# A change to a kernel

A Trainium2 kernel in raw Bass. Each change is traced through the code before it is run; then its result is given, and at the end why.

## The inputs

From the reference program:

~~~python
D_MODEL = 1024
BATCH = 1
SEQ = 1024
DEPTH = 1
DEC_BATCH = 1
DEC_SEQ = 64
PAST_LEN = 1024
CHUNK = 64
NORM_EPS = 1e-6
LOG_FLOOR = 1e-30
HG_HEADS = 4
HG_DK = 128
HG_DV = 128
HG_KW = HG_HEADS * HG_DK
HG_W = HG_HEADS * HG_DV
GLA_HEADS = 4
GLA_DK = 64
GLA_DV = 128
GLA_KW = GLA_HEADS * GLA_DK
GLA_W = GLA_HEADS * GLA_DV
GLA_GATE_RANK = 16
GLA_GATE_NORM = 16.0
IN_SPLITS = (HG_KW, HG_KW, HG_W, HG_W, GLA_KW, GLA_KW, GLA_W, GLA_W, GLA_GATE_RANK, D_MODEL, D_MODEL)
IN_COLS = sum(IN_SPLITS)
N_GROUPS = 4
EXPERTS_PER_GROUP = 8
N_EXPERTS = N_GROUPS * EXPERTS_PER_GROUP
TOPK_IN_GROUP = 2
D_EXPERT = 512
MOE_BLOCK = 128
kernel_name = 'hybrid_hgrn2_gla_hmoe_stream_step'
_drawn_inputs = setup_inputs
def setup_inputs(seed: int = 0) -> dict:
    key = jax.random.key(seed)
    ks = jax.random.split(key, 32)
    f32 = jnp.float32
    def nrm(k, shape, scale):
        return jax.random.normal(k, shape, f32) * scale
    D = D_MODEL
    return {
        'x_prompt': nrm(ks[0], (BATCH, SEQ, D), 1.0),
        'x_sample': nrm(ks[1], (DEC_BATCH, DEC_SEQ, D), 1.0),
        'c_prompt': nrm(ks[2], (BATCH, D), 1.0),
        'c_sample': nrm(ks[3], (DEC_BATCH, D), 1.0),
        'state_hgrn': nrm(ks[4], (DEPTH, DEC_BATCH, HG_HEADS, HG_DK, HG_DV), 0.5),
        'state_gla': nrm(ks[5], (DEPTH, DEC_BATCH, GLA_HEADS, GLA_DK, GLA_DV), 2.0),
        'w_ada': nrm(ks[6], (DEPTH, D, 6 * D), 0.5 * D ** -0.5),
        'b_ada': nrm(ks[7], (DEPTH, 6 * D), 0.02),
        'norm_mix': 1.0 + nrm(ks[8], (DEPTH, D), 0.02),
        'norm_ffn': 1.0 + nrm(ks[9], (DEPTH, D), 0.02),
        'w_in': nrm(ks[10], (DEPTH, D, IN_COLS), D ** -0.5),
        'hg_lb': nrm(ks[11], (DEPTH, HG_KW), 0.5),
        'hg_onorm': 1.0 + nrm(ks[12], (DEPTH, HG_DV), 0.02),
        'w_gk2': nrm(ks[13], (DEPTH, GLA_GATE_RANK, GLA_KW), GLA_GATE_RANK ** -0.5),
        'b_gk': nrm(ks[14], (DEPTH, GLA_KW), 0.1),
        'gla_onorm': 1.0 + nrm(ks[15], (DEPTH, GLA_DV), 0.02),
        'w_br_a': nrm(ks[16], (DEPTH, HG_W, D), HG_W ** -0.5),
        'w_br_b': nrm(ks[17], (DEPTH, GLA_W, D), GLA_W ** -0.5),
        'w_out': nrm(ks[18], (DEPTH, D, D), D ** -0.5),
        'w_rg': nrm(ks[19], (DEPTH, D, N_GROUPS), D ** -0.5),
        'b_rg': nrm(ks[20], (DEPTH, N_GROUPS), 0.01),
        'w_re': nrm(ks[21], (DEPTH, D, N_EXPERTS), D ** -0.5),
        'b_re': nrm(ks[22], (DEPTH, N_EXPERTS), 0.01),
        'w_e_gate': nrm(ks[23], (DEPTH, N_EXPERTS, D, D_EXPERT), D ** -0.5),
        'w_e_up': nrm(ks[24], (DEPTH, N_EXPERTS, D, D_EXPERT), D ** -0.5),
        'w_e_down': nrm(ks[25], (DEPTH, N_EXPERTS, D_EXPERT, D), D_EXPERT ** -0.5),
        'norm_final': 1.0 + nrm(ks[26], (D,), 0.02),
    }
def setup_inputs(seed=0):
    import zlib
    import numpy as np
    out = dict(_drawn_inputs(seed))
    spreads = {}
    factors = {'state_hgrn': 8.0,
     'norm_ffn': 5.388,
     'hg_onorm': 8.0,
     'gla_onorm': 8.0,
     'b_rg': 8.0,
     'b_re': 8.0,
     'norm_final': 2.776}
    for name, (base, spread) in spreads.items():
        noise = np.random.default_rng([zlib.crc32(name.encode()), seed]).standard_normal(out[name].shape)
        drawn = base * np.exp(spread * noise) if base else spread * noise
        out[name] = __import__('jax').numpy.asarray(drawn.astype(out[name].dtype))
    for name, factor in factors.items():
        out[name] = (out[name] * factor).astype(out[name].dtype)
    return out
~~~

## The kernel

This version passes the check below. Parts that the changes do not touch are left out, as marked.

~~~python
from contextlib import ExitStack
from dataclasses import dataclass
from typing import Callable
import numpy as np
import concourse.bass as bass
from concourse import mybir
F32 = mybir.dt.float32
F32R = mybir.dt.float32r
BF16 = mybir.dt.bfloat16
I32 = mybir.dt.int32
U32 = mybir.dt.uint32
ALU = mybir.AluOpType
ACT = mybir.ActivationFunctionType
AX = mybir.AxisListType
P = 128
D = 1024
KD = D // P
# ... lines 18 to 20 left out
NT = T_PROMPT // P
TILES = [(i * P, P) for i in range(NT)] + [(T_PROMPT, T_SAMPLE)]
COLS = [(0, 364), (364, 364), (728, 360)]
# ... lines 24 to 31 left out
HALVES = (64, 32, 16, 8, 4, 2, 1)
# ... lines 33 to 47 left out
class Stage:
# ... lines 49 to 55 left out
    def sb(self, name, shape, dtype=F32, side="left"):
        self.starts[name] = -(-self.nc.sbuf_base // 32) * 32
        return self.ctx.enter_context(self.nc.sbuf_tensor(f"{self.name}_{name}", shape, dtype, side=side))
    def keep_clear(self, start, size):
        at = -(-self.nc.sbuf_base // 32) * 32
        assert at <= start
        self.sb(f"clear{start}", [P, (start + size - at) // 4])
    def over(self, name, other, start, shape, dtype=F32):
        return self.nc.alloc_sbuf_tensor_at(f"{self.name}_{name}", shape, dtype, offset=self.starts[other] + start)
    def psum(self, name, shape, dtype=F32):
        return self.ctx.enter_context(self.nc.psum_tensor(f"{self.name}_psum_{name}", shape, dtype))
    def sem(self, name):
        s = self.nc.alloc_semaphore(f"{self.name}_{name}")
        self.sems.append(s)
        return s
    def soft_sem(self, name):
        s = self.nc.alloc_semaphore(f"{self.name}_{name}")
        self.soft.append(s)
        return s
    def block(self):
# ... lines 76 to 89 left out
class Conditioning:
    loads: Callable
# ... lines 92 to 106 left out
def condition(nc, a, s, h, h_hi, h_lo, ident, eps, spaces):
# ... lines 108 to 114 left out
    w = [s.over(f"ada{j}", "k0", 16384 * i, [P, KD, AC]) for i, j in enumerate((0, 2, 1, 3))]
# ... lines 116 to 124 left out
    c_cols, stat, scale, shift = spaces["c_cols"], spaces["stat"], spaces["scale"], spaces["shift"]
# ... lines 126 to 128 left out
    p_ada = [spaces["p_tok"][:, P:2 * P], spaces["p_u"][:, 0:P]]
    ORDER = [0, 2, 1, 3]
    place = {j: i for i, j in enumerate(ORDER)}
# ... lines 132 to 141 left out
    w_ada = a["w_ada"].rearrange("l (k p) c -> p (l k) c", p=P)
# ... lines 143 to 149 left out
    def load_ada(sp, j):
        sp.dma_start(w[j][:, :, :], w_ada[:, :, j * AC:(j + 1) * AC]).then_inc(ada_in[j], 16)
    def loads(sp):
# ... lines 153 to 180 left out
        c0, n = COLS[c]
# ... lines 182 to 238 left out
    def affine(act, part, blocks=(0, HK)):
        half, c = divmod(part, len(COLS))
# ... lines 241 to 251 left out
        V = nc.vector
# ... lines 253 to 255 left out
        V.scalar_tensor_tensor(out=q[3], in0=q[0], scalar=EPS, in1=q[2], op0=ALU.add, op1=ALU.mult).then_inc(rstd_dve, 1)
        dve.wait_ge(rstd_dve, 3 * i + 1)
        V.scalar_tensor_tensor(out=q[4], in0=q[3], scalar=-0.5, in1=q[2], op0=ALU.mult, op1=ALU.mult).then_inc(rstd_dve, 1)
        dve.wait_ge(rstd_dve, 3 * i + 2)
        V.scalar_tensor_tensor(out=q[5], in0=q[4], scalar=1.5, in1=q[2], op0=ALU.add, op1=ALU.mult).then_inc(rstd_dve, 1)
# ... lines 261 to 270 left out
    def keep_ada(dve, j):
        dve.wait_ge(ada_done, place[j] + 1)
        if j == ORDER[0]:
            dve.wait_ge(bias_in, 64)
        for r in range(4):
            rr = slice(32 * r, 32 * r + 2)
            m = nc.vector.tensor_tensor(mod[rr, j, :], p_ada[place[j] % 2][rr, :], mod[rr, j, :], ALU.add)
        m.then_inc(ada_kept, 1)
    def set_affine(dve, half):
        dve.wait_ge(mod_turned, half + 1)
        ks = slice(half * (KD // 2), (half + 1) * (KD // 2))
# ... lines 282 to 286 left out
    def prepare(dve):
        V = nc.vector
        dve.wait_ge(c_act, 3)
        V.scalar_tensor_tensor(out=c_tmp[:, :], in0=small[0:2 * KD, :], scalar=0.0, in1=c_tmp[:, :],
                               op0=ALU.min, op1=ALU.subtract).then_inc(c_dve, 1)
# ... lines 292 to 294 left out
        V.tensor_copy(c_cols[:, :, :], p_small[:, 0:2 * KD].rearrange("p (g k) -> p k g", g=2)).then_inc(c_ready, 1)
# ... lines 296 to 334 left out
        c0, n = COLS[c]
# ... lines 336 to 338 left out
    def ada(pe, j):
        pe.wait_ge(ada_in[j], 16)
        if place[j] >= 2:
            pe.wait_ge(ada_kept, place[j] - 1)
            pe.wait_ge(affine_ready, 1)
        for k in range(KD):
            for r in range(4):
                m = nc.tensor.matmul(p_ada[place[j] % 2][32 * r:32 * r + 2, :], c_cols[:, k, :],
# ... lines 347 to 375 left out
    return Conditioning(loads=loads, more_loads=more_loads, last_rows=last_rows, full_rows=full_rows, set_up=set_up, round_channels=round_channels, normalise=normalise,
                        prepare=prepare, keep_ada=keep_ada, set_affine=set_affine, low_channels=low_channels,
                        turn_rows=turn_rows, turn=turn, ada=ada, turn_mod=turn_mod, sems=[turned_act, turned_dve, lo_done, sumsq])
def mixers(nc, a, h, h_hi, h_lo, m_hi, m_lo, merged, ident, mod_d, mix_d, gate_d, outs, consts, ahead):
    UNITS = [("gla", 0), ("gla", 1), ("hg", 0), ("hg", 1), ("hg", 2), ("hg", 3)]
    NU, NC = len(UNITS), len(COLS)
    SUB = [2 if kind == "gla" else 1 for kind, _ in UNITS]
    NS = [(NT + 1) * n for n in SUB]
    HG = [kind == "hg" for kind, _ in UNITS]
    NX = [4 if kind == "gla" else 2 for kind, _ in UNITS]
    AX_ = [2 if kind == "gla" else 1 for kind, _ in UNITS]
    def total(per, u):
        return sum(per[:u])
    N_HG = [total([int(x) for x in HG], u) for u in range(NU + 1)]
    J0, H0, G0 = ([total(per, u) for u in range(NU + 1)] for per in (NS, SUB, NX))
    N_GLA = [u - N_HG[u] for u in range(NU + 1)]
    def column(u, name):
# ... lines 393 to 396 left out
        base.update({f"x{n}": GATE_B + n * P + 3 * i * P for n in range(4)})
        return base[name] + i * P
    def first(u):
        return ["z"] if HG[u] else ["logit", "k"]
    def middle(u):
        if HG[u]:
            return ["q", "x0", "g0", "v0"]
        return ["q"] + [f"x{n}" for n in range(AX_[u])] + [f"v{n}" for n in range(SUB[u])] + [f"g{n}" for n in range(SUB[u])]
    def filling(u):
        groups = []
        if u + 1 < NU:
# ... lines 408 to 410 left out
    def filled(u, j):
        groups = filling(u)
        if u + 1 == NU:
            return [g for some in groups[j:j + 1] for g in some]
        now = groups[-(-len(groups) * j // NS[u]):-(-len(groups) * (j + 1) // NS[u])]
        return [g for some in now for g in some]
    order = [((0, name), c) for name in first(0)[::-1] for c in range(NC)]
    for u_ in range(NU):
        order += [((u_, name), c) for name in middle(u_) for c in range(NC)] + [g for some in filling(u_) for g in some]
    loads = [b for b, c in order if c == 0 and b[1] != "logit"]
    place = {g: i for i, g in enumerate(order)}
    load_no = {b: i for i, b in enumerate(loads)}
    def filled_by(u, name):
        of = u if name[0] == "x" else u + 1
        return next(j for j in range(NS[u]) if ((of, name), NC - 1) in filled(u, j))
    masks, eps = consts["masks"], consts["eps"]
    with Stage(nc, "x") as s:
# ... lines 428 to 447 left out
        late_mod = s.sb("late_mod", [P, KD, P])
        spaces = {"c_cols": s.sb("c_cols", [P, KD, 2]), "scale": s.sb("scale", [P, KD, 2]), "shift": s.sb("shift", [P, KD, 2]),
                  "stat": s.sb("stat", [P, 6, NT + 1]), "norm_cols": s.sb("norm_cols", [P, KD])}
        late = [s.over(f"late_{name}", name, 0, [P, 2, 512]) for name in ("v1", "g1", "lr")]
# ... lines 452 to 454 left out
        gates = [(v[1], g[1])] + [(t1, tg) if i % 2 else (x[0], x[1]) for i in range(1, KD)]
        p_proj, p_sc = ahead["p_m"][:, 0:2, :], ahead["p_m"][:, 2:4, :]
        p_diag, p_far = p_sc[:, :, 0:NSB * SB], p_sc[:, :, 512 - P:512]
        p_tok, p_o, p_u = s.psum("tok", [P, 512]), s.psum("o", [P, 2, 512]), s.psum("u", [P, 512])
# ... lines 459 to 461 left out
        proj_done, proj_kept = s.sem("proj_done"), s.sem("proj_kept")
# ... lines 463 to 467 left out
        gate_out = [s.sem(f"gate_out{i}") for i in range(2)]
# ... lines 469 to 471 left out
        o_done, o_kept, u_done, state_ready = s.sem("o_done"), s.sem("o_kept"), s.sem("u_done"), s.sem("state_ready")
        state_zero, state_in, state_out = s.sem("state_zero"), s.sem("state_in"), s.sem("state_out")
        o_sq, ms_done, rstd_ln, rstd_done = s.sem("o_sq"), s.sem("ms_done"), s.sem("rstd_ln"), s.sem("rstd_done")
        o_scaled, o_ready, o_out = s.sem("o_scaled"), s.sem("o_ready"), [s.sem(f"o_out{i}") for i in range(2)]
# ... lines 476 to 482 stand in the diff
        late_in, late_bias, late_done, late_kept, late_out = (
            [s.sem(f"late_in{i}") for i in range(3)], s.sem("late_bias"), s.sem("late_done"), s.sem("late_kept"), s.sem("late_out"))
        consts_in = s.sem("consts_in")
        spaces.update(p_o=p_o, p_sc=p_sc, p_tok=p_tok, p_u=p_u)
        cond = condition(nc, a, s, h, h_hi, h_lo, ident, eps, spaces)
        turned_act, turned_dve, chan_low, squares = cond.sems
        c_cols = spaces["c_cols"]
        block = s.block()
# ... lines 491 to 502 stand in the diff
        NB, LAST, MIX_ROWS = KD // 2, HG_HEADS - 1, [4, 5, 6, 7, 0, 1, 2]
        bank_a, bank_b = [p_sc[:, 0], p_sc[:, 1], p_o[:, 1]], [p_proj[:, 0], p_proj[:, 1], p_o[:, 0]]
        starts = {kind: a[name].rearrange("l b h k v -> (l b h k) v") for kind, name in (("hg", "state_hgrn"), ("gla", "state_gla"))}
        def kept(u, name):
            return (place[(u, name), NC - 1] + 1)
        def own_rows(u):
            return [slice(sub * (P // SUB[u]), (sub + 1) * (P // SUB[u])) for sub in range(SUB[u])]
        def out_landed(u, sub):
# ... lines 511 to 516 stand in the diff
            cond.last_rows(sp)
            cond.more_loads(sp)
            sp.dma_start(lr_w[:, :, :], w_cols[:, :, LR:LR + RANK]).then_inc(lr_in, 16)
# ... lines 520 to 522 left out
            for n, (u, name) in list(enumerate(loads))[1:]:
# ... lines 524 to 527 left out
                if n == 1:
                    sp.dma_start(consts["shapes"], a["shapes"][:, 0:NMASK + P + 4 * (NT + 1)]).then_inc(consts_in, 16)
                    sp.dma_start(consts["onorm_hg"], a["hg_onorm"].rearrange("l v -> v l")).then_inc(consts_in, 16)
# ... lines 531 to 544 stand in the diff
                for half in range(2):
# ... lines 546 to 565 stand in the diff
            gate_rows(1)
            sp.wait_ge(gate_out[1], 16 * (G0[NU] // 2))
            gate_rows(2)
            for i in range(3, KD):
                branch_weights(i)
                sp.wait_ge(piece_done, (i - 1) * NC)
                gate_rows(i)
                if i == 3:
                    sp.wait_ge(o_kept, J0[NU])
                    sp.wait_ge(state_ready, NU * (NT + 1))
                    sp.wait_ge(state_out, 16 * 2 * H0[NU])
# ... lines 577 to 581 left out
            sp.wait_ge(late_out, 64)
        @block.gpsimd
        def _(pool):
# ... lines 585 to 587 left out
            for n in range(len(loads)):
                reach(pool, w_in[n % 2], 16 * (n // 2 + 1))
                if n >= 2:
                    reach(pool, proj_done, place[loads[n - 2], NC - 1] + 1)
# ... lines 592 to 601 left out
            def branch_high(i):
                n = len(loads) + i
                pool.wait_ge(w_in[n % 2], 16 * (len(loads) // 2 + 2 * (i // 2 + 1)))
                if i < 2:
                    pool.wait_ge(proj_done, place[loads[n - 2], NC - 1] + 1)
# ... lines 607 to 611 left out
            for n, row in enumerate(MIX_ROWS):
# ... lines 613 to 616 left out
        @block.tensor
        def _(pe):
            def project(u, name, c):
                c0, n = COLS[c]
                e = place[(u, name), c]
                reach(pe, proj_kept, e - 1)
                if name == "logit":
                    i = UNITS[u][1]
                    nc.tensor.matmul(p_proj[:, e % 2, 0:n], gk2[:, i * P:(i + 1) * P], lr[:, c0:c0 + n],
                                     start=True, stop=True).then_inc(proj_done, 1)
                    return
                i = load_no[u, name]
                if c == 0:
                    reach(pe, w_lo_done, i + 1)
                for k_ in range(KD):
# ... lines 632 to 649 stand in the diff
                nc.tensor.transpose(p_tok[0:n, 0:P], ke[:, t0:t0 + n], ident[:, :])
                for sub in range(SUB[u]):
                    m = nc.tensor.transpose(p_tok[0:n, (1 + sub) * P:(2 + sub) * P], v[sub][:, t0:t0 + n], ident[:, :])
                m.then_inc(tok_turned, 1)
            def scores(u, j):
                i, sub = divmod(j, SUB[u])
                t0, n = TILES[i]
                ch = slice(sub * (P // SUB[u]), (sub + 1) * (P // SUB[u]))
# ... lines 658 to 663 left out
                for i_, l in enumerate([None] + list(range(2, NL))):
                    for b0 in range(0, n, SB):
                        block_pair(p_diag[b0:b0 + SB, j % 2, i_ * SB:(i_ + 1) * SB], l, t0 + b0, t0 + b0, SB)
# ... lines 667 to 672 left out
            def outputs(u, j):
                i, sub = divmod(j, SUB[u])
                t0, n = TILES[i]
                ch = slice(sub * (P // SUB[u]), (sub + 1) * (P // SUB[u]))
                po = p_o[:, j % 2, 0:n]
                vt = tok[:, i % 2, 1 + sub, :]
                if sub == 0:
# ... lines 680 to 682 left out
                    reach(pe, state_ready, u * (NT + 1) + i)
                reach(pe, o_kept, J0[u] + j - 1)
                reach(pe, sc_ready, J0[u] + j + 1)
                if i:
                    nc.tensor.matmul(po, state[:, i % 2 if i < NT else 2, sub, :], qe[:, t0:t0 + n], start=True, stop=False)
# ... lines 688 to 693 stand in the diff
            def mean_square(u, sub, c):
                c0, n = COLS[c]
# ... lines 696 to 698 left out
            def last_square(c):
                c0, n = COLS[c]
                u = NU - 1
# ... lines 702 to 707 stand in the diff
            def branch_product(i, row, c, out, start, stop):
                c0, n = COLS[c]
                slot = (len(loads) + i) % 2
                return split_matmul(nc, out[:, 0:n], (w_hi[:, slot, row, :], w_lo[:, slot, row, :]),
                                    (h_hi[:, row, c0:c0 + n], h_lo[:, row, c0:c0 + n]), start, stop)
            def branch_b(i, c):
                pe.wait_ge(w_lo_done, len(loads) + i + 1)
# ... lines 715 to 718 left out
                else:
                    pe.wait_ge(o_kept, J0[NU])
# ... lines 721 to 725 left out
            def branch_a(i, c, rows):
                if i:
                    pe.wait_ge(a_gated, (i - 1) * NC + c + 1)
                elif c < 2:
                    pe.wait_ge(sc_ready, J0[NU])
# ... lines 731 to 738 left out
            def first_block(half, c):
# ... lines 740 to 746 left out
                if half:
                    m.then_inc(proj_done, 1)
# ... lines 749 to 780 left out
            for c in range(NC):
                pe.wait_ge(lr_kept, c + 1)
                project(0, "logit", c)
            for u in range(NU):
# ... lines 785 to 791 stand in the diff
                            mean_square(u - 1, 0, 2)
                        if u and SUB[u - 1] == 2 and not HG[u] and n_ == 2:
                            mean_square(u - 1, 1, c)
                        if u and SUB[u - 1] == 2 and HG[u] and (n_ == 2 and c > 0 or n_ == 3 and c == 0):
# ... lines 796 to 801 stand in the diff
                turn(u, 0)
                for j in range(NS[u]):
                    if j + 1 < NS[u]:
                        if (j + 1) % SUB[u] == 0:
                            turn(u, (j + 1) // SUB[u])
# ... lines 807 to 812 stand in the diff
            branch_b(0, 0)
            branch_b(0, 1)
# ... lines 815 to 829 left out
            for t, (bank, gated) in enumerate(((p_proj, b_gated), (p_sc, a_gated))):
                pe.wait_ge(gated, (KD - 1) * NC + 2)
                for half in range(2):
                    cols = slice(512 * half, 512 * half + 512)
                    split_matmul(nc, bank[:, half, :], (m_hi[:, 0, t * P:(t + 1) * P], m_lo[:, 0, t * P:(t + 1) * P]),
                                 (ahead["first"][0][:, 0, cols], ahead["first"][0][:, 1, cols]), True, False)
        @block.scalar
        def _(act):
            nc.scalar.preload_act_table_set("natural_log_exp_and_others")
            def keep(u, name, c):
                c0, n = COLS[c]
                e = place[(u, name), c]
                if name[0] == "x" and c == 0:
                    xi = G0[u] + int(name[1])
                    reach(act, gate_out[xi % 2], 16 * (xi // 2))
                if name[0] == "v" and c == 0:
                    reach(act, o_out[int(name[1])], out_landed(u, int(name[1])))
                if name[0] == "g" and c == 0 and u:
                    reach(act, o_ready, H0[u - 1] + 1 if name == "g0" else H0[u])
                reach(act, proj_done, e + 1)
                bank = p_sc[:, 0] if (u, name, c) == (0, "k", 2) else p_proj[:, e % 2]
                dst = {"z": k[u % 2], "k": k[u % 2], "q": q, "logit": b, "v0": v[0], "v1": v[1], "g0": g[0], "g1": g[1]}.get(name)
                if dst is None:
                    dst = x[xi_of(u, name) % 2]
                if name == "logit":
# ... lines 855 to 860 left out
            def xi_of(u, name):
                return G0[u] + int(name[1])
# ... lines 863 to 901 left out
            def temp_free(u, xs, gs):
                reach(act, x_dve, G0[u] + xs)
                reach(act, g_dve, 2 * (H0[u] + gs))
            def gate_x_part(u, n_, part):
                xi = G0[u] + n_
# ... lines 907 to 913 left out
            def gate_x_out(u, n_):
                xi = G0[u] + n_
# ... lines 916 to 919 left out
                act.dma_start(gate_d[2 * i + n_ if HG[u] else KD + 4 * i + n_], x[xi % 2][:, :]).then_inc(gate_out[xi % 2], 16)
# ... lines 921 to 931 left out
            def keep_output(u, j):
                i, sub = divmod(j, SUB[u])
# ... lines 934 to 942 left out
            def square(u, sub):
                reach(act, o_kept, J0[u + 1])
                reach(act, b_done, (NT + 1) * min(u + 2, NU))
# ... lines 946 to 954 left out
            def output_out(u, sub):
                kind, i = UNITS[u]
                reach(act, o_ready, H0[u] + sub + 1)
                act.dma_start(mix_d[i if HG[u] else HG_HEADS + 2 * i + sub], v[sub][:, :]).then_inc(o_out[sub], 16)
            def states_out(u):
                kind, i = UNITS[u]
                prompt, sample = outs[kind]
                for dst, slot, last in ((prompt, 0, NT), (sample, 1, NT + 1)):
                    reach(act, state_ready, u * (NT + 1) + last)
                    for sub, ch in enumerate(own_rows(u)):
# ... lines 965 to 968 left out
            for c, (c0, n) in enumerate(COLS):
# ... lines 970 to 975 left out
            for c in range(NC):
                keep(0, "logit", c)
            for part in range(3):
                decay_part(0, part)
            for u in range(NU):
# ... lines 981 to 1041 left out
                else:
# ... lines 1043 to 1049 left out
                    rest = middle(u)[2:]
                    for n_, name in enumerate(rest):
# ... lines 1052 to 1075 left out
                reach(act, state_ready, u * (NT + 1))
                act.wait_ge(state_zero, 1)
                for sub, ch in enumerate(own_rows(u)):
                    act.dma_start(state[ch, 2, sub, :], starts[kind][i * P + ch.start:i * P + ch.stop, :]).then_inc(state_in, 16)
                keep_tok(u, 0)
                for j in range(NS[u]):
# ... lines 1082 to 1085 left out
                    for (of, name), c in filled(u, j):
# ... lines 1087 to 1091 left out
                    if u + 1 == NU and 6 <= j < 9:
                        gate_x_part(u, NX[u] - 1, j - 6)
                    if u + 1 < NU and 0 <= j - filled_by(u, first(u + 1)[0]) < 3:
# ... lines 1095 to 1101 left out
            u = NU - 1
            square(u, 0)
            for c, (c0, n) in enumerate(COLS):
                act.wait_ge(ms_done, H0[u] * NC + c + 1)
                nc.scalar.activation(t1[:, c0:c0 + n], (p_u if c == 1 else p_tok)[:, 0:n], ACT.Ln, bias=eps[:, :]).then_inc(rstd_ln, 1)
                act.wait_ge(rstd_ln, H0[u] * NC + c + 1)
                nc.scalar.activation(t1[:, c0:c0 + n], t1[:, c0:c0 + n], ACT.Exp, scale=-0.5).then_inc(last_exp, 1)
            for c, (c0, n) in enumerate(COLS):
# ... lines 1110 to 1113 left out
            for i in range(KD):
                for c, (c0, n) in enumerate(COLS):
# ... lines 1116 to 1121 left out
                if i + 2 == KD:
                    act.wait_ge(w_lo_done, len(loads) + KD)
# ... lines 1124 to 1126 left out
            reach(act, state_out, 16 * 2 * H0[NU])
        @block.vector
        def _(dve):
# ... lines 1130 to 1149 left out
            def level_diff(u, l):
                h = HALVES[l]
                bb, m = halves(b, h)
                ll, _ = halves(lev[:, l], h)
# ... lines 1154 to 1170 left out
            def level_keys(u, l):
                ll, _ = halves(lev[:, l], HALVES[l])
                kk, _ = halves(k[u % 2], HALVES[l])
                reach(dve, lev_exp, u * NL + l + 1)
                V.tensor_tensor(ll[:, :, 0, :], ll[:, :, 0, :], kk[:, :, 0, :], ALU.mult).then_inc(lev_half, 1)
            def level_queries(u, l):
                ll, _ = halves(lev[:, l], HALVES[l])
                qq, _ = halves(q, HALVES[l])
# ... lines 1179 to 1184 left out
            def gate_x(u, n_):
                xi = G0[u] + n_
# ... lines 1187 to 1204 left out
            def mask(u, j):
                i, sub = divmod(j, SUB[u])
# ... lines 1207 to 1219 left out
            def advance(u, j):
                i, sub = divmod(j, SUB[u])
# ... lines 1222 to 1226 left out
                reach(dve, state_ready, u * (NT + 1) + i)
                if i == NT:
                    reach(dve, state_in, 16 * H0[u + 1])
                for s_, ch in enumerate(own_rows(u)):
                    new = V.scalar_tensor_tensor(out=state[ch, to, s_, :], in0=state[ch, of, s_, :], scalar=eb_last[ch, u % 2, i:i + 1],
                                                 in1=p_u[ch, s_ * DV:(s_ + 1) * DV], op0=ALU.mult, op1=ALU.add)
                new.then_inc(state_ready, 1)
            low_no = 0
            def next_low():
                nonlocal low_no
                n = low_no
                if n == len(loads) + KD:
# ... lines 1239 to 1246 left out
            def last_output(c):
                c0, n = COLS[c]
                u = NU - 1
                part = v[0][:, c0:c0 + n]
                dve.wait_ge(last_exp, c + 1)
                dve.wait_ge(o_kept, J0[NU])
# ... lines 1253 to 1262 left out
            def gate_b(i, c):
                c0, n = COLS[c]
                dve.wait_ge(b_done_m, i * NC + c + 1)
                V.tensor_tensor(merged[:, i, c0:c0 + n], gates[i][1][:, c0:c0 + n], bank_b[c][:, 0:n], ALU.mult).then_inc(b_gated, 1)
            def gate_a(i, c):
# ... lines 1268 to 1270 left out
                V.tensor_tensor(part, gates[i][0][:, c0:c0 + n], bank_a[c][:, 0:n], ALU.mult).then_inc(a_gated, 1)
                dve.wait_ge(a_gated, i * NC + c + 1)
                V.tensor_tensor(merged[:, i, c0:c0 + n], merged[:, i, c0:c0 + n], part, ALU.add).then_inc(piece_done, 1)
            def merged_low(i, c0, n):
# ... lines 1275 to 1290 stand in the diff
            dve.wait_ge(squares, NT + 1)
            next_low()
            dve.wait_ge(filled_in, 2)
# ... lines 1294 to 1304 left out
            for u in range(NU):
# ... lines 1306 to 1356 left out
                    gate_g_scale(u, 0)
                else:
                    next_low()
# ... lines 1360 to 1371 stand in the diff
                            next_low()
                    if j == 3:
                        gate_g(u, SUB[u] - 1)
                    if j == 5:
                        gate_g_scale(u, SUB[u] - 1)
                    if u + 1 < NU:
# ... lines 1378 to 1383 left out
                if u + 1 < NU:
# ... lines 1385 to 1390 left out
            last_output(2)
            last_low(1)
            last_low(2)
# ... lines 1394 to 1400 stand in the diff
                    merged_low(i - 1, 0, T)
                if i + 1 == KD:
                    for k_ in range(2):
# ... lines 1404 to 1413 left out
def rstd_newton(V, eng, q, done, n0):
    V.tensor_scalar(q[:, 3:4], q[:, 0:1], EPS, q[:, 2:3], ALU.add, ALU.mult).then_inc(done, 1)
    reach(eng, done, n0 + 1)
    V.tensor_scalar(q[:, 4:5], q[:, 3:4], q[:, 2:3], -0.5, ALU.mult, ALU.mult).then_inc(done, 1)
    reach(eng, done, n0 + 2)
    V.tensor_scalar(q[:, 5:6], q[:, 4:5], 1.5, q[:, 2:3], ALU.add, ALU.mult).then_inc(done, 1)
    reach(eng, done, n0 + 3)
# ... lines 1421 to 1434 left out
def out_router(nc, a, mod_d, x2_d, h2_d, m_hi, m_lo, ident, consts, route, early, ahead):
    NTT, SPAN = NT + 1, 32
    eid, pos, wts, m_all = route["eid"], route["pos"], route["wts"], route["m_all"]
    with Stage(nc, "o") as s:
# ... lines 1439 to 1445 left out
        at = s.sb("at", [P, 2, 2, P], BF16)
# ... lines 1447 to 1450 left out
        rows.update({(0, i): s.sb(f"rows0{i}", [P, D]) for i in range(3)})
# ... lines 1452 to 1462 left out
        gate_in, rows_in, rows_scaled, small_in, ready = s.sem("gate_in"), s.sem("rows_in"), s.sem("rows_scaled"), s.sem("small_in"), s.sem("ready")
# ... lines 1464 to 1479 left out
        gmax, gsum, group, best, first, second, ratio, den, g8 = (scratch(NTT, 1) for _ in range(9))
        gap, cand_g, one_g = (scratch(NTT, 4) for _ in range(3))
        picked = scratch(NTT * 4, 8).rearrange("p (t g) e -> p t g e", g=4)
        sel, below, cand, one_e = (scratch(NTT, 8) for _ in range(4))
# ... lines 1484 to 1488 left out
        def sync(sp):
# ... lines 1490 to 1494 left out
            def mod_rows(g, i):
                sp.dma_start(rows[g, i][:, :], mod_d[g:g + 1, PARTS[i] * D:(PARTS[i] + 1) * D].partition_broadcast(P)).then_inc(rows_in, 16)
            sp.dma_start(rows[0, 0][:, :], mod_d[0:1, PARTS[0] * D:(PARTS[0] + 1) * D].partition_broadcast(P)).then_inc(gate_in, 16)
# ... lines 1498 to 1502 left out
            for g, i in ROW_ORDER[1:]:
                mod_rows(g, i)
# ... lines 1505 to 1579 left out
        def vector(dve):
# ... lines 1581 to 1680 left out
            def place(t):
# ... lines 1682 to 1684 left out
                for k in range(2):
                    V.tensor_scalar(at[0:n, t % 2, k, :], consts["slots"][0:n, :], pos[0:n, t, k:k + 1], None, ALU.is_equal)
# ... lines 1687 to 1699 left out
            dve.wait_ge(gate_in, 16)
            first_end = BATCHES[0][1]
            for t in range(NTT):
                if t == NT:
                    find_ranks(0)
                    place(0)
                    place(1)
                residual(t)
                if t == NT:
                    place(2)
                    place(3)
                norm(t)
                if t == NT:
                    place(4)
                    place(5)
# ... lines 1715 to 1724 left out
            for i in range(first_end, NTT):
                place(i)
# ... lines 1727 to 1738 left out
        def tensor(pe):
# ... lines 1740 to 1787 left out
            def table(t, b):
# ... lines 1789 to 1791 left out
                for k in range(2):
                    m = nc.tensor.matmul(p_r[:, 384:384 + 2 * NE], at[0:n, t % 2, k, :], digits[0:n, t % 2, k].rearrange("p a e -> p (a e)"),
# ... lines 1794 to 1821 left out
F = 512
CAP = 128
RING = 8
NOVER = 2 * T // (CAP + 1)
# ... lines 1826 to 1832 left out
def half_rows(part, half):
    n = KD // 2 if part != "d" else F // P // 2
    return slice(half * n, (half + 1) * n)
# ... lines 1836 to 1840 left out
def experts(nc, a, mod_d, x2_d, outs, consts, route, table_d, h2_d, y_d, ident, early, router):
    N, KF, HALF = CAP, F // P, 512
    order = weight_order()
    place = {m: i for i, m in enumerate(order)}
    with Stage(nc, "e") as s:
# ... lines 1846 to 1855 left out
        p_g, p_u, p_h = s.psum("g", [P, F]), s.psum("u", [P, F]), s.psum("h", [P, KF, N])
        p_c = s.psum("c", [P, 512])
        NTT = NT + 1
# ... lines 1859 to 1868 left out
        before, owner = s.sb("before", [1, NOVER, NE]), s.sb("owner", [1, NOVER])
        whole = NSLOT // P * P
        filled, counted, placed, slots_ready, emptied, tabled, valued = (
            s.sem("filled"), s.sem("counted"), s.sem("placed"), s.sem("slots_ready"), s.soft_sem("emptied"), s.soft_sem("tabled"),
            s.sem("valued"))
        x_in, y_out = ([s.soft_sem(f"{x}{i}") for i in range(2)] for x in ("x_in", "y_out"))
        hi_done, lo_done = ({m: s.sem(f"{m}_{x}_done") for m in "gud"} for x in ("hi", "lo"))
# ... lines 1876 to 1917 left out
        block = s.block()
# ... lines 1919 to 1928 left out
        def staged(part, e, half):
            return weight_rows(w[place[part, e, half] % RING], part)
        @block.sync
        def _(sp):
            router.sync(sp)
            for i, (part, e, half) in enumerate(order):
                if i < RING:
                    continue
# ... lines 1937 to 1971 left out
        @block.gpsimd
        def _(pool):
# ... lines 1974 to 2059 left out
        @block.scalar
        def _(act):
            router.scalar(act)
            def high(part, e, halves=(0, 1)):
                for half in halves:
                    i = place[part, e, half]
# ... lines 2066 to 2071 left out
            def x_high(e):
                if e == 0:
                    for half in range(2):
                        ks = slice(half * KD // 2, (half + 1) * KD // 2)
# ... lines 2076 to 2161 left out
        def _(dve):
# ... lines 2163 to 2170 left out
            V.memset(ones_b[:, :], 1.0).then_inc(filled, 1)
            V.memset(ones[:, :], 1.0).then_inc(filled, 1)
# ... lines 2173 to 2192 left out
            def hidden(e):
# ... lines 2194 to 2203 left out
                V.tensor_tensor(hid[:, :], hid[:, :], p_u[0:N, :], ALU.mult).then_inc(hid_done, 1)
# ... lines 2205 to 2207 left out
            def list_overflow(part):
# ... lines 2209 to 2213 left out
                if part == 1:
                    dve.wait_ge(filled, 2)
# ... lines 2216 to 2262 left out
            with dve.If(n > 0):
                dve.wait_ge(v_tbl_in, landed(1))
                V.tensor_scalar(v_src[:, :], v_tbl[:, :], 1, None, ALU.logical_shift_right).then_inc(v_src_ready, 1)
                with dve.Fori(0, n) as e:
# ... lines 2267 to 2273 left out
                    V.tensor_tensor(v_act[:, :], v_act[:, :], p_u[:, :], ALU.mult).then_inc(v_hid_ready, 1)
# ... lines 2275 to 2304 left out
            done = 0
            for i, (ta, tb) in enumerate(GROUPS):
                for t in range(done, min(tb + 1, NTT)):
                    mixed(t)
                done = min(tb + 1, NTT)
                normed(i)
        @block.tensor
        def _(pe):
# ... lines 2313 to 2321 left out
            def gate_up(e):
                reach(pe, x_lo_done, e + 2 if e else 1)
                for part, p, done in (("g", p_g, g_done), ("u", p_u, u_done)):
# ... lines 2325 to 2333 left out
                    m.then_inc(done, 1)
# ... lines 2335 to 2378 left out
            pe.wait_ge(filled, 2)
# ... lines 2380 to 2391 left out
            with pe.If(n > 0):
                pe.wait_ge(v_cleared, after(1))
                pe.wait_ge(y_kept, NE)
                with pe.Fori(0, n) as e:
# ... lines 2396 to 2402 left out
                    for w_, p, into, done in ((v_wg, p_g, v_w_in[0], v_g_done), (v_wu, p_u, v_w_in[1], v_u_done)):
# ... lines 2404 to 2409 left out
                        m.then_inc(done, 1)
# ... lines 2411 to 2445 left out
def program(nc, a, outs, scratch):
    with Stage(nc, "all") as s:
# ... lines 2448 to 2455 left out
        NTT = NT + 1
# ... lines 2457 to 2507 left out
~~~

## The check

Each version is built for the chip and then run in the instruction-level simulator with its race detector on. The run must end, and the outputs must be finite and agree with the reference within bounds. A version can fail by a data race, a semaphore race, a deadlock, NaN or inf, wrong values, a read of memory that it has not written, or a refusal by the build. The simulator fills memory that was never written with NaN and refuses most reads of bytes that still belong to an earlier tile.

## Change 1, to the kernel above

~~~diff
--- before.py
+++ after.py
@@ -476,7 +476,7 @@
         land_in, mix_hi_done, mix_lo_done = [s.sem(f"land_in{i}") for i in range(2)], s.sem("mix_hi_done"), s.sem("mix_lo_done")
         last_exp, last_scaled, last_ready, last_hi, last_lo = (
             s.sem("last_exp"), s.sem("last_scaled"), s.sem("last_ready"), s.sem("last_hi"), s.sem("last_lo"))
-        gate_in = [s.sem(f"gate_in{i}") for i in range(2)]
+        gate_in = [s.sem(f"gate_in{i}") for i in range(3)]
         a_done, b_done_m, a_gated, b_gated, piece_done = (
             s.sem("a_done"), s.sem("b_done_m"), s.sem("a_gated"), s.sem("b_gated"), s.sem("piece_done"))
         m_hi_done, m_lo_done = s.sem("m_hi_done"), s.sem("m_lo_done")
@@ -491,12 +491,20 @@
         w_ada = a["w_ada"].rearrange("l (k p) c -> p (l k) c", p=P)
         late_bias_rows = a["b_ada"].rearrange("l (j r c) -> l j r c", r=4, c=P)
         mod_rows = mod_d.rearrange("g (j r c) -> g j r c", r=4, c=P)
-        LATE_FIRST, LATE_CHUNKS = 2 * D // 512, {3: (0, 3), 4: (3, 6), 5: (6, 8)}
-        late_at = {}
-        for u_, (ja, jb) in LATE_CHUNKS.items():
-            points = [(u_, name, c) for name in middle(u_)[:3] for c in range(NC)]
-            for i_, p in enumerate(range(4 * ja, 4 * jb)):
-                late_at.setdefault(points[len(points) * i_ // (4 * (jb - ja))], []).append(p)
+        LATE_FIRST, LATE_PIECES = 2 * D // 512, 32
+        late_points = {(u, j): n for u in (2, 3, 4) for j, n in ((-1, 2), (0, 1), (4, 3), (6, 3))}
+        late_points.update({(5, -1): 2, (5, 0): 1, (5, 2): 2})
+        late_parts, late_point = {}, []
+        for point, n in late_points.items():
+            first_ = len(late_point)
+            late_point += [point] * n
+            for p in range(first_, first_ + n):
+                late_parts.setdefault((point, p // 4), []).append(p)
+        late_parts = [(point, j, pieces) for (point, j), pieces in late_parts.items()]
+        def late_load(p):
+            u, j = late_point[p]
+            done = [(u, middle(u)[-1])] + [block for j_ in range(j) for block, c in filled(u, j_)]
+            return load_no[done[-1]] + 1
         w_cols = a["w_in"].rearrange("l (k p) c -> p (l k) c", p=P)
         w_branch = [a[name].rearrange("l (k p) c -> p (l k) c", p=P) for name in ("w_br_a", "w_br_b")]
         w_out = a["w_out"].rearrange("l (k p) c -> p (l k) c", p=P)
@@ -511,6 +519,14 @@
             return 16 * (sum(1 for n in SUB[:u] if n > sub))
         @block.sync
         def _(sp):
+            def late_piece(p):
+                if p == 0:
+                    sp.wait_ge(o_out[1], out_landed(NU, 1))
+                    sp.wait_ge(proj_done, place[(1, "logit"), NC - 1] + 1)
+                if p >= 3:
+                    sp.wait_ge(late_done, p - 2)
+                c0, k0 = (LATE_FIRST + p // 4) * 512, 2 * (p % 4)
+                sp.dma_start(late[p % 3][:, :, :], w_ada[:, k0:k0 + 2, c0:c0 + 512]).then_inc(late_in[p % 3], 16)
             cond.loads(sp)
             col = column(*loads[0])
             sp.dma_start(w[:, 0], w_cols[:, :, col:col + P]).then_inc(w_in[0], 16)
@@ -531,14 +547,9 @@
                     sp.dma_start(consts["onorm_gla"], a["gla_onorm"].rearrange("l v -> v l")).then_inc(consts_in, 16)
                     for r in range(4):
                         sp.dma_start(late_mod[32 * r:32 * r + 2], late_bias_rows[:, LATE_FIRST:, r, :].partition_broadcast(2)).then_inc(late_bias, 16)
-                for p in [p for c in range(NC) for p in late_at.get((*loads[n - 1], c), ())] if n else ():
-                    if p == 0:
-                        sp.wait_ge(o_out[1], out_landed(NU, 1))
-                        sp.wait_ge(proj_done, place[(1, "logit"), NC - 1] + 1)
-                    if p >= 3:
-                        sp.wait_ge(late_done, p - 2)
-                    c0, k0 = (LATE_FIRST + p // 4) * 512, 2 * (p % 4)
-                    sp.dma_start(late[p % 3][:, :, :], w_ada[:, k0:k0 + 2, c0:c0 + 512]).then_inc(late_in[p % 3], 16)
+                for p in range(LATE_PIECES):
+                    if late_load(p) == n:
+                        late_piece(p)
             def branch_weights(i):
                 n = len(loads) + i
                 sp.wait_ge(w_lo_done, n - 1)
@@ -546,20 +557,23 @@
                     sp.dma_start(w[:, n % 2, half * NB:(half + 1) * NB], w_branch[half][:, :, i * P:(i + 1) * P]).then_inc(w_in[n % 2], 16)
             def gate_rows(i):
                 for half in range(2):
-                    sp.dma_start(gates[i][half][:, :], gate_d[i + half * KD]).then_inc(gate_in[i % 2], 16)
+                    sp.dma_start(gates[i][half][:, :], gate_d[i + half * KD]).then_inc(gate_in[i % 3], 16)
             branch_weights(0)
             branch_weights(1)
-            sp.wait_ge(gate_out[0], 16 * (G0[NU] // 2))
-            sp.wait_ge(gate_out[1], 16 * (G0[NU] // 2 - 1))
-            sp.wait_ge(late_done, 4 * LATE_CHUNKS[NU - 1][1])
-            gate_rows(0)
-            sp.wait_ge(late_kept, len(LATE_CHUNKS))
-            for r in range(4):
-                sp.dma_start(mod_rows[:, LATE_FIRST:, r, :], late_mod[32 * r:32 * r + 2]).then_inc(late_out, 16)
+            for p in range(LATE_PIECES):
+                if late_load(p) == len(loads):
+                    late_piece(p)
             sp.wait_ge(proj_done, len(order))
             sp.wait_ge(o_out[0], out_landed(NU - 1, 0))
             for n, row in enumerate(MIX_ROWS):
                 sp.dma_start(land[:, row, :], mix_d[row]).then_inc(land_in[n // NB], 16)
+            sp.wait_ge(gate_out[0], 16 * (G0[NU] // 2))
+            sp.wait_ge(gate_out[1], 16 * (G0[NU] // 2 - 1))
+            sp.wait_ge(late_done, LATE_PIECES)
+            gate_rows(0)
+            sp.wait_ge(late_kept, len(late_parts))
+            for r in range(4):
+                sp.dma_start(mod_rows[:, LATE_FIRST:, r, :], late_mod[32 * r:32 * r + 2]).then_inc(late_out, 16)
             branch_weights(2)
             sp.wait_ge(last_scaled, NC)
             sp.wait_ge(x_dve, G0[NU])
@@ -632,18 +646,23 @@
                     m = split_matmul(nc, p_proj[:, e % 2, 0:n], (w_hi[:, i % 2, k_, :], w_lo[:, i % 2, k_, :]),
                                      (h_hi[:, k_, c0:c0 + n], h_lo[:, k_, c0:c0 + n]), k_ == 0, k_ == KD - 1)
                 m.then_inc(proj_done, 1)
-            def late_ada(u, name, c):
-                for p in late_at.get((u, name, c), ()):
-                    j, q_ = divmod(p, 4)
-                    at = (1 + j - LATE_CHUNKS[u][0]) * P
-                    pe.wait_ge(late_in[p % 3], 16 * (p // 3 + 1))
-                    if p == 4 * LATE_CHUNKS[u][0]:
-                        pe.wait_ge(state_ready, u * (NT + 1))
-                    for i in range(2):
-                        for r in range(4):
-                            m = nc.tensor.matmul(p_u[32 * r:32 * r + 2, at:at + P], c_cols[:, 2 * q_ + i, :],
-                                                 late[p % 3][:, i, r * P:(r + 1) * P], start=(p % 4 == 0 and i == 0), stop=(p % 4 == 3 and i == 1))
-                    m.then_inc(late_done, 1)
+            def late_ada(u, j):
+                for no, (point, _, pieces) in enumerate(late_parts):
+                    if point != (u, j):
+                        continue
+                    at = (1 + no % 3) * P
+                    pe.wait_ge(state_ready, u * (NT + 1) + max(j, 0))
+                    before = sum(1 for at_, _, _ in late_parts if at_ < point)
+                    if before:
+                        pe.wait_ge(late_kept, before)
+                    for p in pieces:
+                        pe.wait_ge(late_in[p % 3], 16 * (p // 3 + 1))
+                        for i in range(2):
+                            for r in range(4):
+                                m = nc.tensor.matmul(p_u[32 * r:32 * r + 2, at:at + P], c_cols[:, 2 * (p % 4) + i, :],
+                                                     late[p % 3][:, i, r * P:(r + 1) * P], start=(p == pieces[0] and i == 0),
+                                                     stop=(p == pieces[-1] and i == 1))
+                        m.then_inc(late_done, 1)
             def turn(u, i):
                 t0, n = TILES[i]
                 reach(pe, tok_kept, u * (NT + 1) + i)
@@ -688,6 +707,8 @@
                 rows = slice(0, n)
                 nc.tensor.matmul(po, vt[rows, :], sc[rows, j % 2, 0:n], start=(i == 0), stop=True).then_inc(o_done, 1)
                 if sub == SUB[u] - 1:
+                    if (u, j) in late_points:
+                        pe.wait_ge(late_kept, sum(1 for point, _, _ in late_parts if point <= (u, j)))
                     nc.tensor.matmul(p_u[:, 0:SUB[u] * DV], tok[0:n, i % 2, 0, :],
                                      tok[0:n, i % 2, 1:1 + SUB[u], :].rearrange("p a c -> p (a c)"),
                                      start=True, stop=True).then_inc(u_done, 1)
@@ -702,6 +723,7 @@
                 pe.wait_ge(o_sq, H0[u] + 1)
                 if c == 1:
                     pe.wait_ge(state_ready, NU * (NT + 1))
+                    pe.wait_ge(late_kept, len(late_parts))
                 if c == 2:
                     pe.wait_ge(rstd_ln, H0[u] * NC + 1)
                 nc.tensor.matmul((p_u if c == 1 else p_tok)[:, 0:n], mean[:, :], t1[:, c0:c0 + n], start=True, stop=True).then_inc(ms_done, 1)
@@ -785,7 +807,6 @@
                 for n_, name in enumerate(middle(u)):
                     for c in range(NC):
                         project(u, name, c)
-                        late_ada(u, name, c)
                         if u and n_ == 0 and c > 0:
                             mean_square(u - 1, 0, c - 1)
                         if u and n_ == 1 and c == 0:
@@ -796,6 +817,7 @@
                             mean_square(u - 1, 1, (c - 1) % NC)
                 reach(pe, lev_ready, (u + 1) * NL)
                 scores(u, 0)
+                late_ada(u, -1)
                 reach(pe, ends_ready, 2 * u + 2)
                 pe.wait_ge(proj_kept, kept(u, f"v{SUB[u] - 1}"))
                 reach(pe, rstd_ln, H0[u] * NC)
@@ -807,6 +829,7 @@
                     for ahead_ in (1, 2):
                         if j % 2 == 0 and j + ahead_ < NS[u]:
                             scores(u, j + ahead_)
+                    late_ada(u, j)
                     for (of, name), c in filled(u, j):
                         project(of, name, c)
                     outputs(u, j)
@@ -1275,16 +1298,20 @@
                 dve.wait_ge(m_hi_done, i + 1 if n == T else i + 1 + [x for x, _ in COLS].index(c0))
                 V.tensor_tensor(m_lo[:, i, c0:c0 + n], merged[:, i, c0:c0 + n], m_hi[:, i, c0:c0 + n].bitcast(F32),
                                 ALU.subtract).then_inc(m_lo_done, 1)
-            def keep_late(u):
-                ja, jb = LATE_CHUNKS[u]
-                dve.wait_ge(late_bias, 64)
-                dve.wait_ge(late_done, 4 * jb)
-                for j in range(ja, jb):
-                    at = (1 + j - ja) * P
+            def keep_late(u, j_):
+                for no, (point, j, pieces) in enumerate(late_parts):
+                    if point != (u, j_):
+                        continue
+                    at = (1 + no % 3) * P
+                    if no == 0:
+                        dve.wait_ge(late_bias, 64)
+                    else:
+                        dve.wait_ge(late_kept, no)
+                    dve.wait_ge(late_done, sum(n for at_, n in late_points.items() if at_ <= point))
                     for r in range(4):
                         rr = slice(32 * r, 32 * r + 2)
                         m = V.tensor_tensor(late_mod[rr, j, :], p_u[rr, at:at + P], late_mod[rr, j, :], ALU.add)
-                m.then_inc(late_kept, 1)
+                    m.then_inc(late_kept, 1)
             cond.prepare(dve)
             next_low()
             cond.full_rows(dve)
@@ -1360,12 +1387,13 @@
                 if u:
                     reach(dve, state_out, 16 * 2 * H0[u])
                     V.memset(state[:, 0, :, :], 0.0).then_inc(state_zero, 1)
-                if u in LATE_CHUNKS:
-                    keep_late(u)
                 mask(u, 0)
                 for j in range(NS[u]):
                     if j + 1 < NS[u]:
                         mask(u, j + 1)
+                    if j == 0:
+                        keep_late(u, -1)
+                    keep_late(u, j)
                     advance(u, j)
                     for (of, name), c in filled(u, j - 1) if j else []:
                         if c == 0 and name != "logit":
@@ -1394,7 +1422,7 @@
             next_low()
             gate_x(NU - 1, NX[NU - 1] - 1)
             for i in range(KD):
-                dve.wait_ge(gate_in[i % 2], 32 * (i // 2 + 1))
+                dve.wait_ge(gate_in[i % 3], 32 * (i // 3 + 1))
                 for c in range(NC):
                     gate_b(i, c)
                 if i:
~~~

### Trace

1. The hunks, in order.
- `gate_in` grows from two semaphores to three.
- `LATE_CHUNKS`/`late_at` give way to `late_points`, `late_parts` and `late_load`.
- New `late_piece` on SP: `late[p % 3]`, `late_in`, waits on `o_out[1]`, `proj_done`, `late_done`.
- The load loop issues piece p where `late_load(p) == n`.
- `gate_rows` uses `gate_in[i % 3]`; leftover pieces follow `branch_weights(1)`; the `land` loads move ahead of `gate_rows(0)` and the `mod_rows` stores.
- `late_ada(u, j)`: matmuls into `p_u` columns `at:at + P`, waits on `state_ready`, `late_kept`, `late_in`.
- `outputs` and `last_square` gain `late_kept` waits before writing `p_u`.
- The call in the middle loop goes; `late_ada(u, -1)` follows `scores(u, 0)`; `late_ada(u, j)` precedes the filled projections.
- `keep_late(u, j_)` adds one part at a time into `late_mod` and is called inside the j loop.
- The VectorE wait becomes `gate_in[i % 3], 32 * (i // 3 + 1)`.

2. Counts. Units 2, 3 and 4 take 2+1+3+3 = 9 pieces each, unit 5 takes 2+1+2 = 5; 27 + 5 = 32 = `LATE_PIECES`. Parts as number: point, chunk, pieces:
0: (2,-1), 0, [0,1]; 1: (2,0), 0, [2]; 2: (2,4), 0, [3]; 3: (2,4), 1, [4,5]; 4: (2,6), 1, [6,7]; 5: (2,6), 2, [8]; 6: (3,-1), 2, [9,10]; 7: (3,0), 2, [11]; 8: (3,4), 3, [12,13,14]; 9: (3,6), 3, [15]; 10: (3,6), 4, [16,17]; 11: (4,-1), 4, [18,19]; 12: (4,0), 5, [20]; 13: (4,4), 5, [21,22,23]; 14: (4,6), 6, [24,25,26]; 15: (5,-1), 6, [27]; 16: (5,-1), 7, [28]; 17: (5,0), 7, [29]; 18: (5,2), 7, [30,31].
That is 19 parts, and each chunk receives its four pieces, k rows `2 * (p % 4) + i` = 0..7. The tuples sort in the order PE visits them, and `NS` = 9 for these units, so points 4 and 6 exist.

3. Accumulation. Is a partial sum lost to a cleared bit? The Trainium skill, "PSUM — Partial Sum Buffer", states that a first matmul clears the written-bits of the bank on the quadrants it writes, not the data. Each part has `start=(p == pieces[0] and i == 0)` for each r, one quadrant each, and ends within its point. Parts 2 and 3 share a point: columns 384 and 128, one after the other, so part 3's start leaves part 2's finished data intact. No group stays open across the `start=True` matmul of `outputs`. The highest column is 384 + 128 = 512, inside the bank.

4. `p_u` is one bank; can PE and VectorE meet on it?
- Late write against `advance(u, j-1)`: `state_ready, u * (NT + 1) + max(j, 0)`. Point (2,-1) waits 18, the last advance of unit 1; (2,4) waits 22; (5,2) waits 47.
- Late write against an earlier `keep_late`: `late_kept, before`; (2,0) waits 1, (2,4) waits 2, (5,2) waits 18.
- `keep_late` against late writes: `late_done` up to the whole point; (2,-1) 2, (2,4) 6, (5,2) 32.
- `keep_late` against the state matmul: `outputs` waits `late_kept` 2 at (2,0), which includes (2,-1), 4 at (2,4), 19 at (5,2). Later steps stand behind that wait on PE.
- `last_square` with c == 1 waits 19.
The destination of `mean_square` is left out. All printed pairs are ordered.

5. `late_mod` is read and rewritten per part. Part 0 waits `late_bias` 64 (four DMAs); part `no` waits `late_kept` = no, incremented by the last add of the part before. Same-chunk adds such as parts 0, 1, 2 are therefore chained. The stores wait 19.

6. Ring `late[p % 3]`. Piece p waits `late_done` p-2, so piece p-3 has been multiplied. PE waits `16 * (p // 3 + 1)`: 16 for p = 0, 32 for p = 3, 176 for p = 31, with one DMA in flight per semaphore. Is p-3 always at an earlier point? 3,4,5 need 0,1,2; 6,7,8 need 3,4,5; 9,10 need 6,7; 29 needs 26; 30,31 need 27,28. It is in each case.

7. Can SP's order starve PE? A point's pieces follow load L+1, L being the last block PE projects before the point. By the pattern of `branch_weights`, that load waits `w_lo_done` L, which PE already needs (L+1) to project block L; the loop's own wait is left out. While SP waits on `late_done`, PE needs only blocks up to an earlier point, all loaded. For (5,2) with `late_load == len(loads)`, `branch_weights(1)` waits `w_lo_done` len(loads), which projecting the last block needed too. Pieces 30 and 31 are issued before `proj_done, len(order)`, so projections placed behind `late_ada(5, 2)` can proceed.

8. Piece 0 now starts in unit 2 and overwrites `v1`. It keeps `o_out[1]` at `out_landed(6, 1)` = 32 and the `proj_done` wait for unit 1's logit; `output_out` waits `o_ready`, so the gated output of unit 1 is finished. Pieces 1 and 2 (`g1`, `lr`) are issued behind those waits. Does PE at `late_ada(2, -1)` hold up `output_out(1, 1)`? The last `mean_square(1, 1, 2)` is issued in the middle loop (n_ == 3, c == 0), before `scores(2, 0)`. The position of the `output_out(1, 1)` call is left out; no printed line places it behind `turn(2, 0)`.

9. PE against VectorE in the j loop. `late_ada(u, 0)` waits for `keep_late(u, -1)`, which follows `mask(u, 1)`; `scores(u, 1)` is issued at j = 0 before `late_ada`. At j = 4, `keep_late` follows `mask(u, 5)`, whose scores also precede `late_ada(u, 4)`; `advance(u, 3)` needs only `outputs(u, 3)`. In `outputs` the new wait comes after the `o_done` increment, and `advance(u, j)` follows `keep_late(u, j)` on VectorE, matching PE's order. The printed waits form no cycle.

10. `gate_in`. Rows 0, 1, 2 use separate semaphores, each waited at 32. Row 3 goes to semaphore 0 after `piece_done` 6, when VectorE has passed the wait for row 0; it is waited at 64. Row 6 is issued after `piece_done` 15 and waited at 96; row 7, semaphore 1, at 96. Each wait is met only by its own two DMAs on top of completed ones. `gate_rows(0)` writes `v[1]`, `g[1]` after `late_done` 32.

11. The moved `land` loads lose the `gate_out`, `late_done` 32 and `late_kept` waits. Sources: rows 0,1,2,4,6 are covered by `o_out[0]` = 80, rows 5,7 by `o_out[1]` = 32 from piece 0. SP has also passed `late_done` 29, after `scores(5, 0)`, and all projections. The allocation of `land` is left out, so an overlap with another buffer cannot be judged.

12. Weighing. The printed lines show no fault: counts agree, rings and semaphores are ordered. The riskiest new access is the shared `p_u` bank, VectorE's `keep_late` read beside the state matmul, closed by `pe.wait_ge(late_kept, sum(1 for point, _, _ in late_parts if point <= (u, j)))`. Residual risks lie in omitted lines: a deadlock through `output_out(1, 1)`, then a race on `land`. The version is expected to pass.

Verdict before the run: it passes the check (chance of passing: 77 in 100).

### Result

The version passed the check. It also gave the right result on a Trainium2 chip.

## Why change 1 passed

A near version failed with a data race:

~~~text
PsumBankConflict: PSUM bank conflict (core 0): PE WRITE(x_psum_u) and the earlier DVE READ(x_psum_u) both use PSUM bank 7, partitions 0-31, and nothing orders them: the earlier instruction is DVE instruction #456 and engine PE is only synchronized with DVE instructions through #451.
Prior Instruction I-10214 : DVE TensorTensor wait:S[x_late_kept]>=1 out=[dt.float32@x_late_mod_set:[[1024, 2], [1, 128]]] in=[dt.float32@x_psum_u_set+256:[[512, 2], [1, 128]], dt.float32@x_late_mod_set:[[1024, 2], [1, 128]]] op=AluOpType.add 
[cut]
~~~

From that version to this one (the hunks that bear on the fault; 5 others are left out):

~~~diff
--- before.py
+++ after.py
@@ -493,8 +493,15 @@
         mod_rows = mod_d.rearrange("g (j r c) -> g j r c", r=4, c=P)
         LATE_FIRST, LATE_PIECES = 2 * D // 512, 32
-        late_at = [(2, -1), (2, 0), (2, 2), (2, 4), (2, 6), (3, -1), (3, 0), (3, 2), (3, 4), (3, 6),
-                   (4, -1), (4, 2), (4, 4), (4, 6), (5, 2), (5, 4)]
+        late_points = {(u, j): n for u in (2, 3, 4) for j, n in ((-1, 2), (0, 1), (4, 3), (6, 3))}
+        late_points.update({(5, -1): 2, (5, 0): 1, (5, 2): 2})
+        late_parts, late_point = {}, []
+        for point, n in late_points.items():
+            first_ = len(late_point)
+            late_point += [point] * n
+            for p in range(first_, first_ + n):
+                late_parts.setdefault((point, p // 4), []).append(p)
+        late_parts = [(point, j, pieces) for (point, j), pieces in late_parts.items()]
         def late_load(p):
-            u, j = late_at[p // 2]
+            u, j = late_point[p]
             done = [(u, middle(u)[-1])] + [block for j_ in range(j) for block, c in filled(u, j_)]
             return load_no[done[-1]] + 1
@@ -641,20 +648,20 @@
                 m.then_inc(proj_done, 1)
             def late_ada(u, j):
-                if (u, j) not in late_at:
-                    return
-                at_no = late_at.index((u, j))
-                at = (1 + at_no % 3) * P
-                if at_no == 0:
-                    pe.wait_ge(state_ready, u * (NT + 1))
-                if at_no >= 3:
-                    pe.wait_ge(late_kept, at_no - 2)
-                for p in (2 * at_no, 2 * at_no + 1):
-                    q_ = p % 4
-                    pe.wait_ge(late_in[p % 3], 16 * (p // 3 + 1))
-                    for i in range(2):
-                        for r in range(4):
-                            m = nc.tensor.matmul(p_u[32 * r:32 * r + 2, at:at + P], c_cols[:, 2 * q_ + i, :],
-                                                 late[p % 3][:, i, r * P:(r + 1) * P], start=(p % 2 == 0 and i == 0), stop=(p % 2 == 1 and i == 1))
-                    m.then_inc(late_done, 1)
+                for no, (point, _, pieces) in enumerate(late_parts):
+                    if point != (u, j):
+                        continue
+                    at = (1 + no % 3) * P
+                    pe.wait_ge(state_ready, u * (NT + 1) + max(j, 0))
+                    before = sum(1 for at_, _, _ in late_parts if at_ < point)
+                    if before:
+                        pe.wait_ge(late_kept, before)
+                    for p in pieces:
+                        pe.wait_ge(late_in[p % 3], 16 * (p // 3 + 1))
+                        for i in range(2):
+                            for r in range(4):
+                                m = nc.tensor.matmul(p_u[32 * r:32 * r + 2, at:at + P], c_cols[:, 2 * (p % 4) + i, :],
+                                                     late[p % 3][:, i, r * P:(r + 1) * P], start=(p == pieces[0] and i == 0),
+                                                     stop=(p == pieces[-1] and i == 1))
+                        m.then_inc(late_done, 1)
             def turn(u, i):
                 t0, n = TILES[i]
@@ -701,4 +708,6 @@
                 nc.tensor.matmul(po, vt[rows, :], sc[rows, j % 2, 0:n], start=(i == 0), stop=True).then_inc(o_done, 1)
                 if sub == SUB[u] - 1:
+                    if (u, j) in late_points:
+                        pe.wait_ge(late_kept, sum(1 for point, _, _ in late_parts if point <= (u, j)))
                     nc.tensor.matmul(p_u[:, 0:SUB[u] * DV], tok[0:n, i % 2, 0, :],
                                      tok[0:n, i % 2, 1:1 + SUB[u], :].rearrange("p a c -> p (a c)"),
@@ -1290,18 +1299,18 @@
                 V.tensor_tensor(m_lo[:, i, c0:c0 + n], merged[:, i, c0:c0 + n], m_hi[:, i, c0:c0 + n].bitcast(F32),
                                 ALU.subtract).then_inc(m_lo_done, 1)
-            def keep_late(u, j):
-                if (u, j) not in late_at:
-                    return
-                at_no = late_at.index((u, j))
-                at = (1 + at_no % 3) * P
-                if at_no == 0:
-                    dve.wait_ge(late_bias, 64)
-                dve.wait_ge(late_done, 2 * at_no + 2)
-                if at_no % 2:
-                    dve.wait_ge(late_kept, at_no)
-                for r in range(4):
-                    rr = slice(32 * r, 32 * r + 2)
-                    m = V.tensor_tensor(late_mod[rr, at_no // 2, :], p_u[rr, at:at + P], late_mod[rr, at_no // 2, :], ALU.add)
-                m.then_inc(late_kept, 1)
+            def keep_late(u, j_):
+                for no, (point, j, pieces) in enumerate(late_parts):
+                    if point != (u, j_):
+                        continue
+                    at = (1 + no % 3) * P
+                    if no == 0:
+                        dve.wait_ge(late_bias, 64)
+                    else:
+                        dve.wait_ge(late_kept, no)
+                    dve.wait_ge(late_done, sum(n for at_, n in late_points.items() if at_ <= point))
+                    for r in range(4):
+                        rr = slice(32 * r, 32 * r + 2)
+                        m = V.tensor_tensor(late_mod[rr, j, :], p_u[rr, at:at + P], late_mod[rr, j, :], ALU.add)
+                    m.then_inc(late_kept, 1)
             cond.prepare(dve)
             next_low()
@@ -1383,8 +1392,8 @@
                     if j + 1 < NS[u]:
                         mask(u, j + 1)
-                    advance(u, j)
                     if j == 0:
                         keep_late(u, -1)
                     keep_late(u, j)
+                    advance(u, j)
                     for (of, name), c in filled(u, j - 1) if j else []:
                         if c == 0 and name != "logit":
~~~

The fragile place is `p_u`, allocated as `[P, 512]` fp32: one PSUM bank that now carries the late matmuls, the state matmul of `outputs` and VectorE's reads at interleaved times. The rule comes from the Trainium skill, "PSUM — Partial Sum Buffer": two engines on one bank and quadrant collide even at disjoint columns, with an error and wrong reads. The message agrees.

In the near version the read is `keep_late`'s add at `x_psum_u_set+256` with `x_late_kept>=1`, so `at_no` = 1, point (2,0). It stood after `advance(u, j)`, so `state_ready` did not cover it. `late_ada` waited `late_kept, at_no - 2` only from `at_no >= 3`, which guards the column slot, not the bank. The PE write is not named; likely the state matmul of `outputs(2, 1)`.

This version closes it in three places:
- `keep_late` now precedes `advance(u, j)`, so `state_ready` also covers those reads.
- `outputs` waits `late_kept, sum(1 for point, _, _ in late_parts if point <= (u, j))` before its `p_u` write, 2 at (2,0).
- `late_ada` waits `state_ready, u * (NT + 1) + max(j, 0)` and `late_kept, before` at each point.

In the other direction, `keep_late` waits `late_done` for the whole point. In the kernel before the change `keep_late` ran once in each of units 3, 4 and 5, ahead of `mask(u, 0)`.

The trace in hindsight. Step 4 decided it: it treated `p_u` as one bank and named the `late_kept` wait in `outputs`; step 9 noted `advance` after `keep_late`.

Step 4's numbers hold. "(5,2) waits 18" for `before` is right, since parts 0 to 17 lie before (5,2), which is 18 parts; the other waits (18, 22, 47; 2, 6, 32; 19) also recount.

Steps 7, 8 and 11 rested on left-out lines: the load loop's wait, the place of `output_out(1, 1)`, the allocation of `land`. The pass settles those doubts, and the one on `mean_square`'s destination, for this run: no deadlock, no race reported.

To carry over. When matmuls and their VectorE evacuation are moved into a loop that shares a PSUM bank with other work, check that every later PE write to that bank, in any column, waits for the last read, and that each read waits for all writes of its point. A wait that only frees a column slot does not order the bank.
